# A change to a kernel

A Trainium2 kernel in raw Bass. Each change is traced through the code before it is run; then its result is given, and at the end why.

## The inputs

From the reference program:

~~~python
D_MODEL = 1024
BATCH = 1
SEQ = 512
DEPTH = 2
GRID_W = 64
CTX_LEN = 256
EXPAND = 2
D_INNER = EXPAND * D_MODEL
HG_HEAD_DIM = 128
HG_HEADS = D_INNER // HG_HEAD_DIM
HG_STREAMS = 5
FT_GROUPS = 8
FT_GROUP_DIM = D_INNER // FT_GROUPS
CHUNK = 64
N_MIXERS = 2
N_HGRN = (DEPTH + 1) // 2
N_FOURIER = DEPTH // 2
EPS = 1e-6
DEPTH_2 = 1
N_META = 16
D_RNN = 1024
N_RNN_HEADS = 4
RNN_HEAD_DIM = D_RNN // N_RNN_HEADS
RNN_CONV_WIDTH = 4
RG_LRU_C = 8.0
D_CONV = 1024
CONV_WIDTH = 31
D_FF = 2816
FFN_RESIDUAL_WEIGHT = 0.5
IN_SIZES = (D_RNN, D_RNN, D_CONV, D_CONV, D_MODEL, D_MODEL)
IN_TOTAL = sum(IN_SIZES)
IN_SPLITS = tuple(int(v) for v in np.cumsum(IN_SIZES)[:-1])
_drawn_inputs = setup_inputs
def setup_inputs(seed=0):
    out = dict(first_inputs(seed))
    for name, value in second_inputs(seed + 1).items():
        if name != "x":
            out[name + "_2"] = value
    return out
def setup_inputs(seed=0):
    import zlib
    import numpy as np
    out = dict(_drawn_inputs(seed))
    spreads = {}
    factors = {'ctx': 7.924,
     'c_ctx': 8.0,
     'ada_b': 4.779,
     'norm_g': 3.14,
     'hg_lb_logits': 6.511,
     'hg_norm_g': 4.358,
     'ffn1_norm_2': 6.461,
     'mix_norm_2': 6.388,
     'b_in_2': 9.824,
     'rnn_conv_b_2': 12.127,
     'rg_b_a_2': 61.123,
     'rg_b_x_2': 49.451,
     'conv_dw_b_2': 64.0,
     'conv_ln_g_2': 61.368,
     'conv_ln_b_2': 200.0,
     'conv_b_proj_2': 200.0,
     'ffn2_norm_2': 21.987,
     'final_norm_2': 21.067}
    for name, (base, spread) in spreads.items():
        noise = np.random.default_rng([zlib.crc32(name.encode()), seed]).standard_normal(out[name].shape)
        drawn = base * np.exp(spread * noise) if base else spread * noise
        out[name] = __import__('jax').numpy.asarray(drawn.astype(out[name].dtype))
    for name, factor in factors.items():
        out[name] = (out[name] * factor).astype(out[name].dtype)
    return out
~~~

## The kernel

This version passes the check below. Parts that the changes do not touch are left out, as marked.

~~~python
from contextlib import ExitStack
import numpy as np
import concourse.bass as bass
from concourse import mybir
F32 = mybir.dt.float32
F32R = mybir.dt.float32r
I32 = mybir.dt.int32
ALU = mybir.AluOpType
ACT = mybir.ActivationFunctionType
ds = bass.ds
P = 128
D = 1024
KD = D // P
E = 2048
HEADS = E // P
T = 512
TT = T // P
TC = 256
CT = TC // P
TA = TC + T
AT = TA // P
GROUPS = 8
META = 16
TM = META + T
HALF = TM // 2
DFF = 2816
FT = DFF // P
FF_GROUPS = (8, 8, 6)
DW = 31
# ... lines 30 to 35 stand in the diff
BF = 258
_sizes = [("c", 2 * KD), ("ada_b0", 16), ("gate_b", 16), ("ada_b1", 16), ("norm_g0", KD), ("norm_g1", KD),
          ("lb", 2 * 2 * HEADS), ("hg_g", 1), ("final_g", KD), ("ffn1_g", KD), ("mix_g", KD),
          ("b_in", 48), ("rw", RW * KD), ("rb", KD), ("b_a", KD), ("b_x", KD), ("lam", KD),
          ("dw", DW * KD), ("dwb", KD), ("ln_g", KD), ("ln_b", KD), ("cpb", KD), ("ffn2_g", KD),
          ("out_g", KD)]
VEC = {}
_at = 0
# ... lines 44 to 51 left out
class Own:
    def __init__(self, eng, sem):
        self.eng, self.sem, self.base, self.i, self.per, self.n = eng, sem, 0, 0, 0, 0
    def mark(self, instruction):
        instruction.then_inc(self.sem, 1)
        self.n += 1
    def wait(self, lag=0):
        self.eng.wait_ge(self.sem, self.i * self.per + self.base + self.n - lag)
# ... lines 60 to 62 left out
    def enter(self, i, per):
        self.base += self.n
        self.n, self.i, self.per = 0, i, per
    def leave(self, trips):
        assert self.n == self.per, f"{self.sem.name}: {self.n} signals an iteration, not {self.per}"
        self.base += trips * self.per
        self.n, self.i, self.per = 0, 0, 0
class Region:
    def __init__(self, nc, start):
        self.nc, self.at, self.start = nc, start, start
    def take(self, name, shape, dt=F32):
        size = int(np.prod(shape[1:])) * 4
        tensor = self.nc.alloc_sbuf_tensor_at(name, shape, dt, offset=self.at)
        self.at += (size + 31) // 32 * 32
        return tensor
    def over(self):
        return Region(self.nc, self.at)
def woven(t, at, size, n, first):
    wide = t.shape[2]
    step = n + (wide if first == 0 else -wide)
    return bass.AP(t, at + first * wide, [[2 * wide, P], [2 * n, size // (2 * n)], [step, 2], [1, n]])
def both(t, size, n, half):
    wide = t.shape[2]
    step = wide + (n if half == 0 else -n)
    return bass.AP(t, half * n, [[2 * wide, P], [step, 2], [2 * n, size // (2 * n)], [1, n]])
# ... lines 88 to 92 left out
def program(nc, wts, ada_in, gate_in, x_in, ctx_in, meta_in, vec_in, mask_in, ident_in, dft_in, chan_in, out):
    nblocks = wts.shape[0]
    with ExitStack() as top:
        def sem(name):
            return top.enter_context(nc.semaphore(name))
        g = Region(nc, (nc.sbuf_base + 63) // 64 * 64)
        w_raw = g.take("w_raw", [P, 2, BLK])
        w_hi = g.take("w_hi", [P, 2, BLK], F32R)
        w_lo = g.take("w_lo", [P, 2, BLK], F32R)
# ... lines 102 to 115 left out
        lbt = g.take("lbt", [P, 6, 2 * HEADS])
        rgc = g.take("rgc", [P, 8, KD])
        r = g.over()
        x0 = r.take("x0", [P, KD, T])
        xc = r.take("xc", [P, KD, TC])
        st_sum, st_sq = r.take("st_sum", [P, 2, T]), r.take("st_sq", [P, T])
        st_tmp, st_tmpc = r.take("st_tmp", [P, 2, T]), r.take("st_tmpc", [P, 3, TC])
        r_tail = r.over()
        r = g.over()
        y_hi = r.take("y_hi", [P, HEADS, T], F32R)
# ... lines 126 to 131 stand in the diff
        f_st = h.take("f_st", [P, 2, TA])
        v_st = h.take("v_st", [P, TA])
        z_st = h.take("z_st", [P, T])
        z_cur = h.take("z_cur", [P, T])
        Q = h.take("Q", [P, 2, T])
        K = h.take("K", [P, 2, TA])
        K_now = h.take("K_now", [P, 2, T])
        ksum = h.take("ksum", [P, T])
        f_tree = h.take("f_tree", [P, 2, TA])
        V = h.take("V", [P, AT, P])
        KT = h.take("KT", [P, 4, P])
        ST = h.take("ST", [P, TT, P])
        states = h.take("states", [P, 5, 2, P])
        osq, rt, ytmp = h.take("osq", [P, T]), h.take("rt", [P, T]), h.take("ytmp", [P, T])
        masks = h.take("masks", [P, LEVELS + 1, P], I32)
        gate_raw = h.take("gate_raw", [P, BLK])
        modulated = h.take("modulated", [P, 2, P])
        ada_raw = (r_tail.take("ada_raw0", [P, 4, BLK]), h_tail.take("ada_raw1", [P, 12, BLK]))
        ada_row = r_tail.take("ada_row", [2, 4, T])
        f = r.over()
        x1 = f.take("x1", [P, KD, T])
        n1 = {k: f.take(f"n1_{k}", [P, 2 if k == "tmp" else 1, T]) for k in ("sum", "sq", "tmp")}
        f_in = f.over()
        g_hi, g_lo = f.take("g_hi", [P, KD, T], F32R), f.take("g_lo", [P, KD, T], F32R)
        F_hi = f.take("F_hi", [P, TT, T], F32R)
        F_lo = f.take("F_lo", [P, TT, T], F32R)
        C_hi = f.take("C_hi", [P, 2, 2, 2, P], F32R)
        C_lo = f.take("C_lo", [P, 2, 2, 2, P], F32R)
        q = f_in.over()
# ... lines 161 to 166 left out
        raw = f.over()
# ... lines 168 to 172 left out
        b = g.over()
# ... lines 174 to 176 left out
        assert b.at <= r.at
        m = b.over()
# ... lines 179 to 181 left out
        m = b.over()
        a_hi, a_lo = m.take("a_hi", [P, KD, T], F32R), m.take("a_lo", [P, KD, T], F32R)
        gate = m.take("gate", [P, 2, KD, T])
        mk = m.over()
# ... lines 186 to 194 left out
        m = m.over()
        mg_hi, mg_lo = m.take("mg_hi", [P, KD, T], F32R), m.take("mg_lo", [P, KD, T], F32R)
        mt, centred_sq = m.take("mt", [P, 2, T]), m.take("centred_sq", [P, KD, T])
        m = b.over()
        fin = m.take("fin", [P, KD, T])
        ps = top.enter_context(nc.psum_tensor("ps", [P, 8, T], F32))
        w_loaded = [sem(f"w_loaded{s}") for s in range(2)]
        hi_ready = [sem(f"hi_ready{s}") for s in range(2)]
        lo_ready = [sem(f"lo_ready{s}") for s in range(2)]
        w_used = [sem(f"w_used{s}") for s in range(2)]
        vec_in_s, x_in_s, xc_in_s, const_in_s, dft_in_s, chan_in_s, x1_in_s, meta_in_s, out_s = [
            sem(n) for n in ("vec_loaded", "x_loaded", "ctx_loaded", "const_loaded", "dft_loaded",
                             "chan_loaded", "x1_loaded", "meta_loaded", "out_stored")]
        ident_in_s = sem("ident_loaded")
        ADA_LOADS = [(ada_raw[0][:], 0, 4), (ada_raw[1][:, 0:4], 4, 8), (ada_raw[1][:, 4:8], 8, 12),
                     (ada_raw[1][:, 8:12], 12, 16)]
        ada_part = sem("ada_part")
        ada_loaded = [sem(f"ada_loaded{n}") for n in range(len(ADA_LOADS))]
        gate_loaded, gate_used = sem("gate_loaded"), sem("gate_used")
        consts_set = sem("consts_set")
        small = {e: sem(f"small_{e}") for e in ("act", "dve")}
        own_s = {e: sem(f"own_{e}") for e in ("act", "dve")}
        ada_done, ada_copied = sem("ada_done"), sem("ada_copied")
        acc_free = sem("acc_free")
        pe_scan, act_scan, dve_scan = sem("pe_scan"), sem("act_scan"), sem("dve_scan")
        PE_SCAN, ACT_SCAN, DVE_SCAN = 18, 7, 11
        gates_ready = sem("gates_ready")
        k_grown, k_woven, tree_grown = sem("k_grown"), sem("k_woven"), sem("tree_grown")
# ... lines 223 to 228 stand in the diff
            return {k: sem(f"{tag}_{k}") for k in ("sum", "mean", "root", "tmp", "hi", "lo")}
        N0, N0C, N1, NFIN, NF1, NMIX, NF2, NOUT = [
            norm_sems(t) for t in ("n0", "n0c", "n1", "nfin", "nf1", "nmix", "nf2", "nout")]
        R0, R0C, RC, RF, RD1, RM, RD2 = [
            residual_sems(t) for t in ("r0", "r0c", "rc", "rf", "rd1", "rm", "rd2")]
        meta_scaled, meta_hi = sem("meta_scaled"), sem("meta_hi")
        ft_acc, pe_ft, act_ft, dve_ft = sem("ft_acc"), sem("pe_ft"), sem("act_ft"), sem("dve_ft")
        dft_split = {e: sem(f"dft_split_{e}") for e in ("act", "dve")}
        ffn = {}
        for f_ in ("f1", "f2"):
            sems = {k: sem(f"{f_}_{k}") for k in ("scaled", "gate", "up", "product", "hi", "lo")}
            ffn |= {f"{f_}{c}": (sems, n_ * 8) for n_, c in enumerate("abc")}
        RP = {t: {"res": sem(f"{t}_res")} for t in ("f1a", "f1b", "f2a", "f2b")}
        mx_acc, mx_act, mx_dve = sem("mx_acc"), sem("mx_act"), sem("mx_dve")
        ln_pe, ln_act, ln_dve = sem("ln_pe"), sem("ln_act"), sem("ln_dve")
        ln_norm, ln_silu, ln_hi, ln_lo = [sem(f"ln_{n}") for n in ("norm", "silu", "hi", "lo")]
        conv_done = sem("conv_done")
        YA = {"res": sem("projection_read")}
        mg_sum, mg_hi_s, mg_lo_s = sem("mg_sum"), sem("mg_hi_done"), sem("mg_lo_done")
# ... lines 248 to 251 left out
        def tree(l):
            if l == 0:
                return f_st[:]
            at = TA - (TA >> (l - 1))
            return f_tree[:, :, at:at + (TA >> l)]
# ... lines 257 to 260 left out
        class Stream:
            def __init__(self):
                self.base, self.i, self.per = 0, 0, 0
            def enter(self, i, per):
                self.i, self.per = i, per
            def leave(self, trips):
                self.base += trips * self.per
                self.i = self.per = 0
            def slot(self, k):
                return k % 2, self.i * (self.per // 2) + (self.base // 2 + k // 2)
            def wait_done(self, eng, k):
                s, use = self.slot(k)
                eng.wait_ge(w_used[s], use + 2)
        block = top.enter_context(nc.Block())
        @block.sync
        def _(sp):
# ... lines 277 to 280 left out
            with sp.Fori(0, nblocks // 2) as i:
                for s in range(2):
                    sp.wait_ge(lo_ready[s], i + 1)
                    sp.dma_start(w_raw[:, s], wts[ds(i * 2 + s, 1)].rearrange("a p n -> p (a n)")
                                 ).then_inc(w_loaded[s], 16)
        @block.gpsimd
        def _(pool):
# ... lines 288 to 290 left out
            pool.wait_ge(gate_used, 1)
            pool.dma_start(gate_raw[:], gate_in[0:1].rearrange("a p n -> p (a n)")).then_inc(gate_loaded, 16)
            with pool.Fori(0, HEADS - 1) as i:
# ... lines 294 to 300 left out
                pool.wait_ge(gate_used, i + 2)
                pool.dma_start(gate_raw[:], gate_in[ds(i + 1, 1)].rearrange("a p n -> p (a n)")
                               ).then_inc(gate_loaded, 16)
            pool.wait_ge(gates_ready, HEADS)
            for l in range(LEVELS):
                if l:
                    pool.wait_ge(tree_grown, (HEADS - 1) * LEVELS + l)
# ... lines 308 to 310 left out
            pool.wait_ge(w_used[1], 3 * HEADS + 1)
            pool.dma_start(x1[:], x_in).then_inc(x1_in_s, 16)
            pool.wait_ge(y_cut, HEADS)
# ... lines 314 to 317 left out
            pool.wait_ge(NOUT["lo"], KD)
# ... lines 319 to 321 left out
        def _(pe):
            st = Stream()
            def three(outs, whi, wlo, xhi, xlo, start, stop):
                for n, (w, x) in enumerate(((whi, xhi), (whi, xlo), (wlo, xhi))):
                    for o, xp in zip(outs, x):
                        last = nc.tensor.matmul(o, w, xp, start=start and n == 0,
                                                stop=stop and n == 2)
                return last
            def take(k):
                s, use = st.slot(k)
                pe.wait_ge(lo_ready[s], use + 2)
                return s
            def tiles(s, outs, xs, ks, start, stop, first=0):
                for n, k in enumerate(ks):
                    c = slice((first + n) * P, (first + n + 1) * P)
                    last = three(outs, w_hi[:, s, c], w_lo[:, s, c], *xs(k),
                                 start=start and n == 0, stop=stop and n == len(ks) - 1)
                return last
            def whole(hi, lo, a=0, b=T):
                return lambda k: ([hi[:, k, a:b]], [lo[:, k, a:b]])
            def halved(hi, lo):
                return lambda k: ([hi[:, k, 0:HALF], hi[:, k, HALF:TM]],
                                  [lo[:, k, 0:HALF], lo[:, k, HALF:TM]])
# ... lines 345 to 360 left out
            pe.sem_inc(w_used[0], 1)
            pe.sem_inc(w_used[1], 1)
            pe.sem_inc(gate_used, 1)
# ... lines 364 to 381 left out
            def tile(t):
                return slice(t * P, (t + 1) * P)
            def as_cut(N, xs, earlier=0):
                def of(k):
                    pe.wait_ge(N["lo"], k + 1 + earlier)
                    return xs(k)
                return of
# ... lines 389 to 406 stand in the diff
                        s = take(k)
                        free(k)
                        xs = whole(h_hi, h_lo)
                        tiles(s, [ps[:, a]], as_cut(N0, xs) if j is None and k == 0 else xs, range(4), True, False)
                    elif part == "b":
                        xs = whole(h_hi, h_lo)
                        last = tiles(k % 2, [ps[:, a]], as_cut(N0, xs) if j is None and k == 0 else xs,
                                     range(4, 8), False, True, 4)
                        if k in (0, 4):
                            last.then_inc(w_used[k % 2], 1)
                    elif part == "c":
                        xs = whole(hc_hi, hc_lo, 0, TC)
                        tiles(k % 2, [ps[:, c, 0:TC]], as_cut(N0C, xs) if j is None and k == 1 else xs,
                              range(8), True, True
                              ).then_inc(w_used[k % 2], 1)
                    else:
                        free(k)
                        pe.wait_ge(gate_used, i + 2)
                        nc.tensor.matmul(ps[:, c, 2:4], modulated[:, 0], ones_h[:, 0:2], start=True, stop=True)
                        s = take(k)
                        nc.tensor.matmul(ps[:, c, 0:2], modulated[:, 1], ones_h[:, 0:2], start=True, stop=True
                                         ).then_inc(w_used[s], 1)
# ... lines 429 to 492 left out
                    if j is None:
                        return
                    act(6)
                    nc.tensor.matmul(ps[:, 5], ones_h[:], osq[:], start=True, stop=True).then_inc(pe_scan, 1)
                project(0, "a"); turn_v(range(CT, AT)); project(0, "b"); diagonal(); level(0)
                project(1, "a"); level(1); turn_v(range(CT)); project(1, "b"); level(2)
                project(1, "c"); level(3); project(2, "a"); level(4); project(2, "b"); level(5)
# ... lines 500 to 505 stand in the diff
            with pe.Fori(0, HEADS - 1) as j:
# ... lines 507 to 515 stand in the diff
                    for a in range(2):
                        o = bank2(2 * a) if n == TM else [ps[:, 2 * a]]
                        for q in range(nb):
                            s = take(a * nb + q)
                            if q == 0:
                                pe.wait_ge(R["res"], i * 2 + (done + a + 1))
# ... lines 522 to 533 stand in the diff
                def project(k):
                    if i is None:
                        return
                    s = take(k)
                    pe.wait_ge(ft_acc, i * 4 + (k + 1))
                    xs = whole(g_hi, g_lo)
                    tiles(s, [ps[:, k % 2]], as_cut(N1, xs) if j is None and k == 0 else xs, range(8), True, True
                          ).then_inc(w_used[s], 1)
# ... lines 542 to 550 left out
                def over_tokens(a):
# ... lines 552 to 555 left out
                    for t in range(TT):
                        last = three([ps[:, 6 + a]], u_hi[:, a, tile(t)], u_lo[:, a, tile(t)],
                                     [F_hi[:, t]], [F_lo[:, t]], t == 0, t == TT - 1)
                    last.then_inc(pe_ft, 1)
                def over_channels(m_):
# ... lines 561 to 564 left out
                    for part, c0, n in ((0, 0, BF), (1, 256, 256)):
                        for kk in range(2):
                            last = three([ps[:, 4 + 2 * m_ + part, 0:n]], C_hi[:, part, kk, m_],
                                         C_lo[:, part, kk, m_], [p_hi[:, kk, c0:c0 + n]],
# ... lines 569 to 581 left out
            residual(RF, KD // 2, 2, whole(y_hi, y_lo), T)
            def feed_forward(tags, before_, N, last_tag, n, x_, h_, late_mean):
                halves_ = n == TM
                inner = halved(*x_) if halves_ else whole(*x_, META, TM)
                hs = halved(*h_) if halves_ else whole(*h_, META, TM)
                arriving = as_cut(N, inner)
# ... lines 588 to 591 left out
                def one(S, i, before, xs):
                    st.enter(i, 2)
                    for k, reader in ((0, "scaled"), (1, "up")):
# ... lines 595 to 598 left out
                        tiles(s, o, inner if k else xs, range(KD), True, True).then_inc(w_used[s], 1)
                before_R = before_
                for tag, count in zip(tags, FF_GROUPS):
# ... lines 602 to 615 left out
                    residual(R, KD // 2, 1, as_cut(S, hs, before + 1), n, count)
# ... lines 617 to 621 left out
            with pe.Fori(0, KD // 2) as i:
                st.enter(i, 14)
                for k in range(14):
                    s = take(k)
                    if k in WIDE:
                        p_ = WIDE.index(k)
                        pe.wait_ge(mx_acc, i * 14 + 3 + (WIDE[p_ - 2] if p_ > 1 else WIDE[p_ - 2] - 14))
                        xs = halved(n_hi, n_lo) if k < 6 else whole(n_hi, n_lo, META, TM)
                        o = bank2(2 * (p_ % 2)) if k < 6 else [ps[:, 2 * (p_ % 2)]]
                        tiles(s, o, xs if k else as_cut(NMIX, xs), range(KD), True, True).then_inc(w_used[s], 1)
# ... lines 632 to 636 left out
                    for m_ in range(2):
                        last = tiles(s, bank2(4 + 2 * m_), halved(xr_hi, xr_lo), range(2), True, True, 2 * m_)
                    last.then_inc(w_used[s], 1)
# ... lines 640 to 642 left out
            residual(YA, 2, 1, whole(a_hi, a_lo), T)
# ... lines 644 to 648 left out
            residual(YA, 1, 1, whole(a_hi, a_lo), T, done=4)
# ... lines 650 to 653 left out
            residual(YA, 1, 1, whole(a_hi, a_lo), T, done=6)
            residual(YA, KD // 2, 1, as_cut({"lo": ln_lo}, whole(n_hi, n_lo)), T, done=8)
            pe.wait_ge(YA["res"], 2 * KD + 2)
            residual(RM, KD // 2, 1, as_cut({"lo": mg_lo_s}, whole(mg_hi, mg_lo)), T)
# ... lines 658 to 661 left out
        def _(act):
# ... lines 663 to 665 left out
            def cut(k):
                s, use = st.slot(k)
                act.wait_ge(w_loaded[s], use * 16 + 16)
                act.wait_ge(w_used[s], use + 1)
                run(w_hi[:, s], w_raw[:, s], ACT.Copy).then_inc(hi_ready[s], 1)
            def after(k):
                st.wait_done(act, k)
                cut(k + 2)
# ... lines 674 to 678 left out
            def norm_hi(N, hi, tmp, shift):
                for k in range(KD):
                    act.wait_ge(N["tmp"], k + 1)
                    run(hi(k), tmp(k), ACT.Identity, bias=shift(k)).then_inc(N["hi"], 1)
# ... lines 683 to 707 left out
            root(N0, ps[:, 6], st_sq[:])
            cut(0)
            cut(1)
            norm_hi(N0, lambda k: h_hi[:, k], lambda k: st_tmp[:, k % 2], lambda k: ada0[:, k, 0:1])
            root(N0C, ps[:, 6, 0:TC], st_tmpc[:, 2])
            norm_hi(N0C, lambda k: hc_hi[:, k], lambda k: st_tmpc[:, k % 2], lambda k: ada0[:, k, 1:2])
            def act_head(i, j, f):
                def pe(n):
# ... lines 716 to 726 stand in the diff
                    else:
                        after(k)
                def stage(k):
                    if k != 4:
                        refill(k)
                    if i is None:
                        return
                    a, c = ps[:, Z_BANK if k == 4 else k % 2], ps[:, 2 + k % 2]
# ... lines 735 to 738 left out
                    elif k < 3:
# ... lines 740 to 744 left out
                    elif k == 3:
                        if j is not None:
                            pe(5)
                        run(v_st[:, TC:TA], a, ACT.Copy)
                        run(v_st[:, 0:TC], c[:, 0:TC], ACT.Copy).then_inc(acc_free, 1)
                    elif k == 4:
# ... lines 751 to 757 left out
                def copy(n, dst, src):
                    if j is not None:
                        pe(n)
                        run(dst, src, ACT.Copy).then_inc(act_scan, 1)
                def weave(l):
# ... lines 763 to 770 left out
                    run(K_now[:, l % 2], woven(K, TC, T, 2 ** l, 0), ACT.Copy).then_inc(k_woven, 1)
# ... lines 772 to 776 left out
                    if j is not None:
                        pe(18)
                        run(rt[:], ps[:, 5], ACT.Sqrt, bias=eps[:]).then_inc(act_scan, 1)
                def cut_output():
                    if f is not None:
                        act.wait_ge(y_ready, f + 1)
                        run(row(y_hi, f), ytmp[:], ACT.Copy).then_inc(y_hi_ready, 1)
# ... lines 784 to 809 stand in the diff
            st.enter(0, 6)
            act_head(1, 0, None)
            st.leave(1)
            with act.Fori(0, HEADS - 2) as f:
# ... lines 814 to 820 stand in the diff
            def residual(R, trips, nb, src, sq, sums, ahead=True, done=0):
                def one(i):
                    for a in range(2):
                        for q in range(nb):
                            if ahead or not isinstance(i, int):
                                after(a * nb + q)
                        if sums:
# ... lines 828 to 832 left out
                    st.leave(trips)
                else:
                    with act.Fori(0, trips - 1) as i:
                        st.enter(i, 2 * nb)
                        one(i)
                    st.leave(trips - 1)
                    one_last = trips - 1
# ... lines 840 to 850 stand in the diff
            root(N1, ps[:, 6], n1["sq"][:, 0])
            norm_hi(N1, lambda k: g_hi[:, k], lambda k: n1["tmp"][:, k % 2], lambda k: ada1[:, k, 0:1])
            act.wait_ge(dft_in_s, 16)
            run(F_hi[:], F_raw[:], ACT.Copy).then_inc(dft_split["act"], 1)
            act.wait_ge(chan_in_s, 16)
            run(C_hi[:], C_raw[:], ACT.Copy).then_inc(dft_split["act"], 1)
            act.wait_ge(dft_split["dve"], 2)
            def act_group(i, j):
# ... lines 859 to 862 left out
                def stage(k):
# ... lines 864 to 870 left out
                    if k < 2:
                        run(u_st[:, k], ps[:, k % 2], ACT.Copy).then_inc(ft_acc, 1)
                    else:
                        run(zf_st[:, k - 2], ps[:, k % 2], ACT.Silu).then_inc(ft_acc, 1)
                def hi(n, dst, src):
                    if j is not None:
                        pe(n)
                        run(dst, src, ACT.Copy).then_inc(act_ft, 1)
                def tail(m_):
# ... lines 880 to 882 left out
                    run(o_sb[:], ps[:, 5 + 2 * m_, 0:256], ACT.Copy).then_inc(act_ft, 1)
                    dve(5 + 2 * m_)
                    run(row(y_hi, j * 2 + m_), yg[:], ACT.Copy).then_inc(act_ft, 1)
                if i is not None:
                    after(0)
                hi(1, u_hi[:, 0], ps[:, 4])
                hi(1, u_hi[:, 1], ps[:, 5])
# ... lines 890 to 893 left out
                hi(2, p_hi[:, 0], ps[:, 6])
                hi(3, p_hi[:, 1], ps[:, 7])
# ... lines 896 to 911 left out
            def raw_residual(R, N, trips, nb, src, hi, gain, sq):
                for i in range(trips):
                    st.enter(0, 2 * nb)
                    for a in range(2):
# ... lines 916 to 919 left out
                        run(hi(m_), src(m_), ACT.Identity, bias=zero[:], scale=gain(m_)).then_inc(N["hi"], 1)
# ... lines 921 to 924 left out
            run(xg_hi[:, :, 0:META], meta_g[:], ACT.Copy).then_inc(meta_hi, 1)
# ... lines 926 to 934 left out
            def feed_forward(tags, last_R, n, last, gated, product, hi, aside):
                c0 = TM - n
                def one(S, j, before, passed):
# ... lines 938 to 944 left out
                    run(row(hi, i)[:, c0:TM], product[:, 0:n], ACT.Copy).then_inc(S["hi"], 1)
# ... lines 946 to 962 left out
            with act.Fori(0, KD // 2) as i:
# ... lines 964 to 989 left out
                for a in range(2):
                    dve(2 + a)
                    run(xr_hi[:, a], xr[:, a], ACT.Copy).then_inc(mx_act, 1)
# ... lines 993 to 1016 left out
                for a in range(2):
                    dve(9 + a)
                    run(row(a_hi, i * 2 + a), yst[:, a], ACT.Copy).then_inc(mx_act, 1)
# ... lines 1020 to 1039 left out
            for a in range(2):
                after(a)
                for k in range(4 * a, 4 * a + 4):
# ... lines 1043 to 1045 left out
                    run(n_hi[:, k, 0:T], cv[:, k], ACT.Copy).then_inc(ln_hi, 1)
            st.leave(1)
            with act.Fori(0, KD // 2) as i:
                st.enter(i, 2)
                for a in range(2):
                    after(a)
                    act.wait_ge(mg_sum, i * 2 + (a + 1))
                    run(row(mg_hi, i * 2 + a), mt[:, a], ACT.Copy).then_inc(mg_hi_s, 1)
# ... lines 1054 to 1063 left out
        def _(dve):
# ... lines 1065 to 1068 left out
            def cut(k):
                s, use = st.slot(k)
                dve.wait_ge(hi_ready[s], use + 1)
                tt(w_lo[:, s], w_raw[:, s], w_hi[:, s].bitcast(F32), ALU.subtract).then_inc(lo_ready[s], 1)
            def after(k):
                cut(k + 2)
# ... lines 1075 to 1082 left out
            def norm_apply(N, src, gain, shift, tmp, rt_, hi, lo, inverted=False):
# ... lines 1084 to 1086 left out
                for k in range(KD + 1):
                    if k < KD:
                        if k > 1:
                            dve.wait_ge(N["lo"], k - 1)
                        stt(tmp(k), src(k), gain(k), rt_, ALU.mult, ALU.mult).then_inc(N["tmp"], 1)
                    if k:
                        dve.wait_ge(N["hi"], k)
                        stt(lo(k - 1), tmp(k - 1), shift(k - 1), hi(k - 1).bitcast(F32), ALU.add, ALU.subtract
                            ).then_inc(N["lo"], 1)
# ... lines 1096 to 1112 left out
            for tag in ("f1a", "f2a"):
                dve.sem_inc(ffn[tag][0]["scaled"], 1)
                dve.sem_inc(ffn[tag][0]["up"], 1)
                dve.sem_inc(ffn[tag][0]["lo"], 1)
# ... lines 1117 to 1123 left out
            lb = vec[:, VEC["lb"]:VEC["lb"] + 4 * HEADS].rearrange("p (n c) -> p n c", n=2)
            own.link(tt(lbt[:, 0], lb[:, 0], lb[:, 1], ALU.max))
            tt(lbt[:, 1:3], lb, lbt[:, 0:1].broadcast_to([P, 2, 2 * HEADS]), ALU.subtract).then_inc(consts_set, 1)
# ... lines 1127 to 1161 left out
            cut(0)
            cut(1)
# ... lines 1164 to 1171 left out
            norm_apply(N0, lambda k: x0[:, k], lambda k: scale[:, 0, k:k + 1], lambda k: ada0[:, k, 0:1],
                       lambda k: st_tmp[:, k % 2], st_sq[:], lambda k: h_hi[:, k], lambda k: h_lo[:, k], inverted=True)
            norm_apply(N0C, lambda k: xc[:, k], lambda k: scale[:, 1, k:k + 1], lambda k: ada0[:, k, 1:2],
                       lambda k: st_tmpc[:, k % 2], st_tmpc[:, 2], lambda k: hc_hi[:, k], lambda k: hc_lo[:, k])
            dve.wait_ge(const_in_s, 16)
            def dve_head(i, j, f):
                def pe(n):
                    dve.wait_ge(pe_scan, j * PE_SCAN + n)
# ... lines 1180 to 1187 stand in the diff
                    s, use = st.slot(5)
                    dve.wait_ge(gate_loaded, i * 16 + 16)
                    dve.wait_ge(w_loaded[s], use * 16 + 16)
                    dve.wait_ge(w_used[s], use - 1)
                    for n in range(KD):
                        for a, raw in enumerate((gate_raw[:], w_raw[:, s])):
                            src = raw[:, n * P:(n + 1) * P]
                            if n == 0:
# ... lines 1196 to 1201 left out
                            else:
                                last.then_inc((gate_used, lo_ready[s])[a], 1)
                def prepare():
# ... lines 1205 to 1210 left out
                    for d in range(2):
                        own.mark(ts(f_st[:, d], f_st[:, d], lbt[:, 5, ds(i + d * HEADS, 1)],
                                    lbt[:, 4, ds(i + d * HEADS, 1)], ALU.mult, ALU.add))
# ... lines 1214 to 1225 left out
                def merge(l):
# ... lines 1227 to 1233 left out
                    def grow(t, t0, size, half):
                        m0, m_ = t0 // (2 * n), size // (2 * n)
                        by = [prev[:, d, m0:m0 + m_, (1 - half) ^ d] for d in range(2)]
                        return tt(both(t, size, n, half), both(t, size, n, half), paired(*by, n), ALU.mult)
# ... lines 1238 to 1276 left out
                def cut_output():
                    if f is not None:
                        dve.wait_ge(y_hi_ready, f + 1)
                        tt(row(y_lo, f), ytmp[:], row(y_hi, f).bitcast(F32), ALU.subtract).then_inc(y_cut, 1)
# ... lines 1281 to 1288 left out
                        after(4)
                        after(5)
                        prepare()
                    invert_root()
                    gate_output()
                    cut_output()
                    return
# ... lines 1296 to 1319 stand in the diff
                next_block(5)
            st.enter(0, 6)
            dve_head(0, None, None)
            st.leave(1)
            st.enter(0, 6)
            dve_head(1, 0, None)
            st.leave(1)
            with dve.Fori(0, HEADS - 2) as f:
                st.enter(f, 6)
                own.enter(f, PER["head"])
# ... lines 1330 to 1339 stand in the diff
                def one(i, cuts):
                    for a in range(2):
                        for q in range(nb - 1):
                            if cuts:
                                after(a * nb + q)
                        st.wait_done(dve, a * nb + nb - 1)
                        m_ = i * 2 + (a + done)
# ... lines 1347 to 1358 left out
                st.leave(n_loop)
                if not ahead:
                    st.enter(0, 2 * nb)
                    one(trips - 1, False)
                    st.leave(1)
                if sums:
                    close_sums(R, N, *sums)
# ... lines 1366 to 1378 stand in the diff
                         vec[:, VEC["norm_g1"]:VEC["norm_g1"] + KD], ALU.add, ALU.mult))
            norm_apply(N1, lambda k: x1[:, k], lambda k: scale[:, 2, k:k + 1], lambda k: ada1[:, k, 0:1],
                       lambda k: n1["tmp"][:, k % 2], n1["sq"][:, 0], lambda k: g_hi[:, k], lambda k: g_lo[:, k])
            dve.wait_ge(dft_split["act"], 1)
            tt(F_lo[:], F_raw[:], F_hi[:].bitcast(F32), ALU.subtract).then_inc(dft_split["dve"], 1)
            dve.wait_ge(dft_split["act"], 2)
            flat = "p a b c d -> p (a b c d)"
            tt(C_lo[:].rearrange(flat), C_raw[:].rearrange(flat), C_hi[:].rearrange(flat).bitcast(F32),
               ALU.subtract).then_inc(dft_split["dve"], 1)
            dve.wait_ge(dft_split["dve"], 2)
            def dve_group(i, j):
                def lo(n, dst, src, hi):
                    if j is not None:
                        dve.wait_ge(act_ft, j * 8 + n)
                        tt(dst, src, hi.bitcast(F32), ALU.subtract).then_inc(dve_ft, 1)
                def next_block(k):
                    if i is not None:
                        after(k)
                def mirror(m_):
# ... lines 1398 to 1402 left out
                    tt(yf[:, 1:256], e[:, 1:256], o_sb[:, 1:256], ALU.subtract)
# ... lines 1404 to 1408 left out
                    tt(row(y_lo, j * 2 + m_), yg[:], row(y_hi, j * 2 + m_).bitcast(F32), ALU.subtract
                       ).then_inc(dve_ft, 1)
                next_block(0)
                lo(1, u_lo[:, 0], ps[:, 4], u_hi[:, 0])
                lo(2, u_lo[:, 1], ps[:, 5], u_hi[:, 1])
                next_block(1)
                lo(3, p_lo[:, 0], ps[:, 6], p_hi[:, 0])
                lo(4, p_lo[:, 1], ps[:, 7], p_hi[:, 1])
                next_block(2)
                mirror(0)
                next_block(3)
# ... lines 1420 to 1430 left out
            def raw_residual(R, N, trips, nb, src, factor, gain, hi, lo, add):
                with dve.Fori(0, trips) as i:
                    st.enter(i, 2 * nb)
                    for a in range(2):
# ... lines 1435 to 1440 left out
                        dve.wait_ge(N["hi"], m_ + 1)
                        stt(lo(m_), src(m_), gain(m_), hi(m_).bitcast(F32), ALU.mult, ALU.subtract
                            ).then_inc(N["lo"], 1)
# ... lines 1444 to 1459 left out
            own.link(tt(xg_lo[:, :, 0:META], meta_g[:], xg_hi[:, :, 0:META].bitcast(F32), ALU.subtract))
# ... lines 1461 to 1476 left out
            def feed_forward(tags, last_R, N, n, last, rate_, gated, product, hi, lo, meanwhile):
                c0 = TM - n
                def one(S, j, before, aside, passed=0):
# ... lines 1480 to 1488 left out
                    dve.wait_ge(S["lo"], i + (before + 1))
# ... lines 1490 to 1494 left out
                    dve.wait_ge(S["hi"], i + (before + 1))
                    tt(row(lo, i)[:, c0:TM], product[:, 0:n], row(hi, i)[:, c0:TM].bitcast(F32),
                       ALU.subtract).then_inc(S["lo"], 1)
# ... lines 1498 to 1513 left out
            def final_norm(ks):
                def of():
                    for k in ks:
                        own.mark(stt(hb[:, k, META:TM], x1[:, k], col("final_g", k), n1["sq"][:, 0],
                                     ALU.mult, ALU.mult))
                    if ks[-1] == KD - 1:
# ... lines 1520 to 1530 left out
            with dve.Fori(0, KD // 2) as i:
# ... lines 1532 to 1539 left out
                def tap(a, t):
# ... lines 1541 to 1547 left out
                    elif t == 1:
# ... lines 1549 to 1571 left out
                for t in range(RW):
                    for a in range(2):
# ... lines 1574 to 1579 left out
                        elif t < RW - 1:
                            own.mark(stt(xr[:, a], src, w_, xr[:, a], ALU.mult, ALU.add))
                        elif a == 0:
# ... lines 1583 to 1587 left out
                for a in range(2):
                    actv(1 + a)
                    tt(xr_lo[:, a], xr[:, a], xr_hi[:, a].bitcast(F32), ALU.subtract).then_inc(mx_dve, 1)
# ... lines 1591 to 1619 left out
                for a in range(2):
                    actv(7 + a)
                    tt(row(a_lo, i * 2 + a), yst[:, a], row(a_hi, i * 2 + a).bitcast(F32), ALU.subtract
# ... lines 1623 to 1643 left out
            for k in range(KD):
                tt(cv[:, k], cv[:, k], ps[:, 6], ALU.subtract).then_inc(ln_dve, 1)
# ... lines 1646 to 1652 left out
            for a in range(2):
                gated(0, a, 6)
                for k in range(4 * a, 4 * a + 5):
                    if k < 4 * a + 4:
                        stt(cv[:, k], cv[:, k], col("ln_g", k), lroot, ALU.mult, ALU.mult).then_inc(ln_norm, 1)
                    if k > 4 * a:
                        dve.wait_ge(ln_hi, k)
                        tt(n_lo[:, k - 1, 0:T], cv[:, k - 1], n_hi[:, k - 1, 0:T].bitcast(F32), ALU.subtract
                           ).then_inc(ln_lo, 1)
            st.leave(1)
            with dve.Fori(0, KD // 2) as i:
                st.enter(i, 2)
                for a in range(2):
# ... lines 1666 to 1673 left out
                    tt(row(mg_lo, m_), mt[:, a], row(mg_hi, m_).bitcast(F32), ALU.subtract).then_inc(mg_lo_s, 1)
# ... lines 1675 to 1686 left out
            for k in range(KD):
                stt(fin[:, k], hb[:, k, META:TM], col("out_g", k), n2["sq"][:, 0, 0:T], ALU.mult, ALU.mult
                    ).then_inc(NOUT["lo"], 1)
def _cols(a):
    return np.asarray(a).reshape(-1, P).T
def _blocks(w, ks=None):
    w = np.asarray(w)
    k, m = w.shape[0] // P, w.shape[1] // P
    tiles = w.reshape(k, P, m, P).transpose(2, 1, 0, 3)
    groups, at = [], 0
    for n in ks or (KD,) * (k // KD):
        part = tiles[:, :, at:at + n]
        if n < KD:
            part = np.concatenate([part, np.zeros((m, P, KD - n, P), w.dtype)], axis=2)
        groups.append(part.reshape(m, P, BLK))
        at += n
    return groups
def _stream(i):
    out = []
    a1 = _blocks(i["ada_w"][1])[0]
    hg = _blocks(i["hg_w_in"][0])[0].reshape(5, HEADS, P, BLK)
    for h in range(HEADS):
        out += [*hg[:, h], a1[h]]
    wo = _blocks(i["hg_w_out"][0])
    out += [*wo[0][:EARLY], *wo[1][:EARLY]]
    for m in range(EARLY, KD):
        out += [wo[0][m], wo[1][m]]
    fi = _blocks(i["ft_w_in"][0])[0].reshape(2, HEADS, P, BLK)
# ... lines 1715 to 1719 left out
    def feed_forward(name):
        gu, down = _blocks(i[name + "_w_gu_2"][0])[0], _blocks(i[name + "_w_down_2"][0], FF_GROUPS)
        blocks, at = [], 0
        for n, d in zip(FF_GROUPS, down):
            for j in range(at, at + n):
                blocks += [gu[j], gu[FT + j]]
            blocks += list(d)
            at += n
        return blocks
    out += feed_forward("ffn1")
    wi = _blocks(i["w_in_2"][0])[0].reshape(6, KD, P, BLK)
# ... lines 1731 to 1746 left out
def _vectors(i):
    c = np.stack([_cols(i["c"][0]), _cols(i["c_ctx"])], axis=2).reshape(P, 2 * KD)
    lb = np.asarray(i["hg_lb_logits"]).reshape(2, 2, HEADS, P).transpose(3, 0, 1, 2).reshape(P, -1)
    b0, b1 = _cols(i["ada_b"][0]), _cols(i["ada_b"][1])
    parts = [c, b0[:, :16], b0[:, 16:], b1[:, 16:], b1[:, :16], _cols(i["norm_g"][0]), _cols(i["norm_g"][1]), lb,
# ... lines 1752 to 1757 left out
    return np.ascontiguousarray(np.concatenate(parts, axis=1))
# ... lines 1759 to 1773 left out
    return masks, np.eye(P, dtype=np.float32), np.ascontiguousarray(seq), np.ascontiguousarray(chan)
# ... lines 1775 to 1791 left out
~~~

## The check

Each version is built for the chip and then run in the instruction-level simulator with its race detector on. The run must end, and the outputs must be finite and agree with the reference within bounds. A version can fail by a data race, a semaphore race, a deadlock, NaN or inf, wrong values, a read of memory that it has not written, or a refusal by the build. The simulator fills memory that was never written with NaN and refuses most reads of bytes that still belong to an earlier tile.

## Change 1, to the kernel above

~~~diff
--- before.py
+++ after.py
@@ -30,6 +30,7 @@
 RW = 4
 EARLY = 4
 Z_BANK = 2
+LATE = 2
 EPS = 1e-6
 LEVELS = 7
 BLK = KD * P
@@ -126,6 +127,8 @@
         y_lo = r.take("y_lo", [P, HEADS, T], F32R)
         h = r.over()
         h_hi, h_lo = h.take("h_hi", [P, KD, T], F32R), h.take("h_lo", [P, KD, T], F32R)
+        kept = h.over()
+        kept_hi, kept_lo = [kept.take(f"kept_{n}", [P, EARLY, LATE * P], F32R) for n in ("hi", "lo")]
         hc_hi, hc_lo = h.take("hc_hi", [P, KD, TC], F32R), h.take("hc_lo", [P, KD, TC], F32R)
         h_tail = h.over()
         q_st = h.take("q_st", [P, T])
@@ -223,6 +226,7 @@
         y_ready, y_hi_ready = sem("y_ready"), sem("y_hi_ready")
         y_cut = sem("y_cut")
         z_taken = sem("z_taken")
+        kept_s, early_done = sem("kept_hi_done"), sem("early_done")
         def residual_sems(tag):
             return {k: sem(f"{tag}_{k}") for k in ("res", "sq", "add")}
         def norm_sems(tag):
@@ -389,18 +393,21 @@
             def pe_head(i, j):
                 def free(k):
                     pe.wait_ge(acc_free, i * 6 + (k + (1 if k else 0)))
-                def begin_output(k, part):
-                    xs = whole(y_hi, y_lo)
-                    if part == "a":
+                parts = iter([(k, n) for k in range(2 * EARLY) for n in range(2)])
+                def begin_output():
+                    k, n = next(parts)
+                    xs = as_cut({"lo": y_cut}, whole(y_hi, y_lo))
+                    if n == 0:
                         s = take(k)
                         pe.wait_ge(acc_free, HEADS * 6 + 2)
-                        tiles(s, [ps[:, k]], xs, range(4), True, False)
-                    elif part == "b":
-                        tiles(k % 2, [ps[:, k]], xs, range(4, 8), False, False, 4).then_inc(w_used[k % 2], 1)
+                    at, half = k // EARLY * KD, (KD - (LATE if k >= EARLY else 0)) // 2
+                    last = tiles(k % 2, [ps[:, k % EARLY]], xs, range(at + half * n, at + half * (n + 1)),
+                                 k < EARLY and n == 0, False, half * n)
+                    if n:
+                        last.then_inc(w_used[k % 2], 1)
                 def project(k, part):
                     if i is None:
-                        if k < EARLY:
-                            begin_output(k, part)
+                        begin_output()
                         return
                     a, c = Z_BANK if k == 4 else k % 2, 2 + k % 2
                     if part == "a":
@@ -500,6 +507,9 @@
                 project(2, "c"); level(6); project(3, "a"); turn_k(0); project(3, "b"); outer(0)
                 turn_k(1); project(3, "c"); outer(1); turn_k(2); project(4, "a"); outer(2)
                 project(4, "b"); output(); project(5, "ada"); norm()
+                if i is None:
+                    begin_output()
+                    begin_output()
             st.enter(0, 6)
             pe_head(0, None)
             st.leave(1)
@@ -507,9 +517,18 @@
                 st.enter(j, 6)
                 pe_head(j + 1, j)
             st.leave(HEADS - 1)
-            st.enter(0, EARLY)
+            st.enter(0, 2 * EARLY)
             pe_head(None, HEADS - 1)
             st.leave(1)
+            pe.wait_ge(kept_s, EARLY)
+            for n in range(LATE):
+                t = HEADS - LATE + n
+                pe.wait_ge(y_cut, t + 1)
+                for k in range(EARLY):
+                    last = three([ps[:, k]], kept_hi[:, k, n * P:(n + 1) * P], kept_lo[:, k, n * P:(n + 1) * P],
+                                 [y_hi[:, t]], [y_lo[:, t]], False, n == LATE - 1)
+                    if n == LATE - 1:
+                        last.then_inc(early_done, 1)
             def residual(R, trips, nb, xs, n, nk=KD, done=0):
                 with pe.Fori(0, trips) as i:
                     st.enter(i, 2 * nb)
@@ -522,12 +541,6 @@
                             tiles(s, o, xs, range(q * KD, q * KD + nk), q == 0, q == nb - 1
                                   ).then_inc(w_used[s], 1)
                 st.leave(trips)
-            st.enter(0, EARLY)
-            for k in range(EARLY):
-                s = take(k)
-                tiles(s, [ps[:, k]], as_cut({"lo": y_cut}, whole(y_hi, y_lo)), range(8, 16), False, True
-                      ).then_inc(w_used[s], 1)
-            st.leave(1)
             residual(RC, (KD - EARLY) // 2, 2, whole(y_hi, y_lo), T, done=EARLY)
             mean(N1, T, n1["sum"][:, 0])
             def pe_group(i, j):
@@ -716,11 +729,19 @@
                     act.wait_ge(pe_scan, j * PE_SCAN + n)
                 def dve(n):
                     act.wait_ge(dve_scan, j * DVE_SCAN + n)
+                def early_after(k):
+                    if i is not None or j is None:
+                        return
+                    st.wait_done(act, k)
+                    if EARLY <= k + 2 < 2 * EARLY:
+                        s, use = st.slot(k + 2)
+                        act.wait_ge(w_loaded[s], use * 16 + 16)
+                        run(kept_hi[:, k + 2 - EARLY], w_raw[:, s, BLK - LATE * P:BLK], ACT.Copy).then_inc(kept_s, 1)
+                    cut(k + 2)
                 def refill(k):
                     if i is None:
-                        if j is not None and k < EARLY:
-                            after(k)
-                    elif k == 3:
+                        return
+                    if k == 3:
                         s, _ = st.slot(5)
                         st.wait_done(act, k)
                         act.sem_inc(hi_ready[s], 1)
@@ -784,26 +805,34 @@
                 weave(0)
                 copy(1, V[:, CT:AT].rearrange("p t v -> p (t v)"), ps[:, 6])
                 stage(0)
+                early_after(0)
                 weave(1)
                 copy(5, V[:, 0:CT].rearrange("p t v -> p (t v)"), ps[:, 6, 0:TC])
                 weave(2)
                 weave(3)
                 stage(1)
+                early_after(1)
                 weave(4)
                 weave(5)
+                early_after(2)
                 weave(6)
                 stage(2)
+                early_after(3)
                 kt = KT[:].rearrange("p t v -> p (t v)")
                 copy(11, kt, ps[:, 6])
                 copy(13, kt, ps[:, 6])
                 stage(3)
+                early_after(4)
                 copy(15, kt[:, 0:2 * P], ps[:, 6, 0:2 * P])
                 cut_output()
+                early_after(5)
                 refill(4)
                 squares_of_output()
                 stage(4)
+                early_after(6)
                 stage(5)
                 root_of_output()
+                early_after(7)
             st.enter(0, 6)
             act_head(0, None, None)
             st.leave(1)
@@ -814,7 +843,7 @@
                 st.enter(f, 6)
                 act_head(f + 2, f + 1, f)
             st.leave(HEADS - 2)
-            st.enter(0, EARLY)
+            st.enter(0, 2 * EARLY)
             act_head(None, HEADS - 1, HEADS - 2)
             st.leave(1)
             act_head(None, None, HEADS - 1)
@@ -840,11 +869,8 @@
                     for a in range(2):
                         if sums:
                             square_one(R, one_last * 2 + a, src(one_last * 2 + a), sq, 2)
-            st.enter(0, EARLY)
             for k in range(EARLY):
-                after(k)
                 square_one(RC, k, x1[:, k], n1["sq"][:, 0], 2)
-            st.leave(1)
             residual(RC, (KD - EARLY) // 2, 2, lambda m_: row(x1, m_), n1["sq"][:, 0], True, done=EARLY)
             fetch_root()
             act.wait_ge(N1["sum"], 1)
@@ -1180,8 +1206,17 @@
                 def mine(n):
                     dve.wait_ge(dve_scan, j * DVE_SCAN + n)
                 def next_block(k):
-                    if i is not None or k < EARLY:
+                    if i is not None:
                         after(k)
+                def early_after(k):
+                    if i is not None:
+                        return
+                    if EARLY <= k + 2 < 2 * EARLY:
+                        s, use = st.slot(k + 2)
+                        dve.wait_ge(kept_s, k + 3 - EARLY)
+                        tt(kept_lo[:, k + 2 - EARLY], w_raw[:, s, BLK - LATE * P:BLK],
+                           kept_hi[:, k + 2 - EARLY].bitcast(F32), ALU.subtract)
+                    cut(k + 2)
                 def modulation():
                     if i is None:
                         return
@@ -1296,24 +1331,29 @@
                 merge(0)
                 merge(1)
                 next_block(0)
+                early_after(0)
                 merge(2)
                 merge(3)
+                early_after(1)
                 merge(4)
                 next_block(1)
                 merge(5)
+                early_after(2)
                 merge(6)
                 next_block(2)
+                early_after(3)
                 invert_root()
                 passed(0)
                 gate_output()
-                if i is None:
-                    next_block(3)
+                early_after(4)
                 mine(9)
                 passed(1)
                 cut_output()
                 take_z()
+                early_after(5)
                 mine(10)
                 passed(2)
+                early_after(6)
                 modulation()
                 next_block(4)
                 prepare()
@@ -1330,10 +1370,11 @@
                 dve_head(f + 2, f + 1, f)
             st.leave(HEADS - 2)
             own.leave(HEADS - 2)
-            st.enter(0, EARLY)
+            st.enter(0, 2 * EARLY)
             dve_head(None, HEADS - 1, HEADS - 2)
+            dve_head(None, None, HEADS - 1)
+            after(2 * EARLY - 1)
             st.leave(1)
-            dve_head(None, None, HEADS - 1)
             def residual(R, trips, nb, out_row, factor, n, sums, N=None, ahead=True, done=0):
                 if sums and not done:
                     open_sums(R, *sums)
@@ -1366,13 +1407,10 @@
             dve.wait_ge(x1_in_s, 16)
             sums = (n1["sum"][:, 0], n1["sq"][:, 0])
             open_sums(RC, *sums)
-            st.enter(0, EARLY)
             for k in range(EARLY):
-                st.wait_done(dve, k)
+                dve.wait_ge(early_done, k + 1)
                 stt(x1[:, k], ps[:, k], gates[:, k, 0:1], x1[:, k], ALU.mult, ALU.add).then_inc(RC["res"], 1)
-                after(k)
                 add_square(RC, k, *sums)
-            st.leave(1)
             residual(RC, (KD - EARLY) // 2, 2, lambda m_: row(x1, m_), lambda m_: row(gates, m_)[:, 0:1], T,
                      sums, N1, done=EARLY)
             own.link(stt(scale[:, 2], ada1[:, 8:16, 0:1].rearrange("p k n -> p (k n)"), 1.0,
~~~

### Trace

1. Hunks in order.
- `LATE = 2`.
- New SBUF aliases `kept_hi`, `kept_lo` `[P, 4, 256]`, placed at the offset of `hc_hi`.
- New semaphores `kept_s`, `early_done`.
- PE `begin_output()` now takes no arguments and draws `(k, n)` from `parts`. It touches banks 0-3, `w_used`, `acc_free`, `y_cut`. `project` calls it when `i is None`.
- Two more `begin_output()` calls at the end of the last `pe_head`.
- PE enters with 8 blocks, then multiplies the kept tiles with heads 14 and 15 and signals `early_done`. The former second pass over four blocks is removed.
- ACT gets `early_after(0..7)`, writing `kept_hi`. `refill` is reduced. The entry is 8 blocks and the later `after(k)` loop is gone.
- DVE gets `early_after(0..6)`, writing `kept_lo`, and then `after(7)`. The residual waits on `early_done`.

2. Space and aliasing. `kept_hi` is 4 * 256 * 4 = 4096 bytes a partition and so is `kept_lo`. Together they take 8192 bytes, which is exactly `hc_hi` (8 * 256 * 4). Does PE still read `hc_hi` when it is overwritten? The first write is in ACT `early_after(2)`, after `st.wait_done(act, k)` for block 2 of the last stage. PE signals that block after all of head 15's projections. The TensorE page of the Trainium skill says matmuls start and complete in program order. DVE's first `kept_lo` write waits for `kept_s` 1, which follows. The overlay is ordered. `x1` covers the first 16 KiB from the same base (`h_hi`), and the kept tensors start at 32 KiB, so the x1 load misses them.

3. Stream indices. `_stream` emits `wo[0][0..3]` and then `wo[1][0..3]`, so blocks 0-3 hold tiles 0-7 and blocks 4-7 hold tiles 8-15. For k=0: `at` 0, half 4, ranges 0-3 and 4-7. For k=4: `at` 8, half (8-2)//2 = 3, ranges 8-10 and 11-13 with `first` 0 and 3. Tiles 14 and 15 are the last 256 columns, `BLK - LATE * P:BLK`, and are multiplied with `t` = 14, 15. The coverage is complete.

4. Number of parts. `parts` has 16 entries. The project calls in `pe_head` are 0a, 0b, 1a, 1b, 1c, 2a, 2b, 2c, 3a, 3b, 3c, 4a, 4b and 5ada, which is 14. Two calls at the end make 16, so `next(parts)` never runs out.

5. `begin_output` run by hand at build time, in `pe_head(None, 15)`. Call 1, from `project(0, "a")`, draws (0, 0). The branch `if n == 0:` is taken, and `s = take(k)` binds `s` = 0. The wait on `acc_free` 98 follows. The code then reaches `last = tiles(s, [ps[:, k % EARLY]], xs, ...)`, which is outside the branch, and emits tiles 0-3 with start set.

6. Call 2, from `project(0, "b")`, draws (0, 1). The branch is skipped. Is `s` bound some other way? The only assignment in the function is `s = take(k)` at the deeper indentation, inside `if n == 0:`. Python therefore treats `s` as a local of `begin_output`. A new call starts with it unbound and keeps nothing from call 1. No `nonlocal` line appears, and one would not sit inside this fully printed function unseen. The old part "b" avoided the name by passing `k % 2` to `tiles`. The new body still uses `k % 2` for `w_used[k % 2]` but passes `s` to `tiles`. Evaluating that argument raises UnboundLocalError.

7. Can call 2 be avoided? `project` has `if i is None: begin_output(); return`, with no test of part. `pe_head(None, HEADS - 1)` is called outside any device loop, while the program is being built. `project(0, "b")` stands unconditionally in the same line as `project(0, "a")`, after `turn_v(range(CT, AT))`. The second call is made on every build.

8. Remaining places: the kept handshake. For k = 2..5 ACT waits on `w_loaded`, writes `kept_hi[:, 0..3]` with `kept_s` +1, then cuts. DVE waits for `kept_s` 1..4, subtracts, then cuts and raises `lo_ready`. SP reloads `w_raw` only after `lo_ready`, which follows both raw reads. These operands are SBUF fp32 and F32R on ACT and DVE, which is legal.

9. Deadlock check of the last head. Block 2 is taken before level 3, and its cuts need only block 0's use. Block 6 is taken before `output()`, and its cuts need block 4's use, before `outer(0)`. Block 7 is taken after `norm()`. Its DVE cut follows `cut_output`, whose ACT partner precedes ACT's `early_after(5)`. ACT's `early_after(6)` waits for block 6's second part, between output and norm, and `squares_of_output()` stands before it, so norm has its input. `y_cut` 14 is due from the previous head. No cycle shows in the printed order. The internal waits of `merge`, `weave` and `passed` are left out.

10. Hand-over. Blocks 8 and 9 are cut by `early_after(6)` and `early_after(7)` on ACT, and by `early_after(6)` and `after(7)` on DVE. All three engines leave with base advanced by 8, equal to the old 4 + 4. `early_done` rises to 4, and DVE waits for 1..4 before reading banks 0..3. PE touches bank 0 in `residual` only at `RC["res"]` 5. The initial count is left out.

11. Weighing. The storage, index, semaphore and bank changes hold where the lines are printed. The unbound `s` in step 6 does not depend on schedule: it is met on the second `begin_output()` call while the instruction stream is still being generated. Forecast: the kernel should never be built, with a Python error in `begin_output`. Of the listed outcomes, that belongs to a refusal by the build.

Verdict before the run: the build refuses it (chance of passing: 3 in 100).

### Result

The version passed the check.

## Why change 1 passed

A near version deadlocked:

~~~text
DeadlockException: Deadlock detected!
simulate(): machine quiescent with 12 timeline(s) still parked — deadlock:
  Core 0: PE waits for DVE, DVE waits for PE.
  The program has branches, so an instruction said to be still to come may never run.
  Core 0: PE is stuck at I-1188 (Matmult, kernel.py:330): y_cut (Sem142) is 14 and must be >= 15. DVE I-6854 (TensorTensor, kernel.py:1311) would add 1, but comes 13 instructions after I-6834, where DVE is stuck; 1 more instruction would add to it.
[cut]
~~~

From that version to this one (the hunks that bear on the fault; 4 others are left out):

~~~diff
--- before.py
+++ after.py
@@ -31,4 +31,5 @@
 EARLY = 4
 Z_BANK = 2
+LATE = 2
 EPS = 1e-6
 LEVELS = 7
@@ -400,7 +401,7 @@
                         s = take(k)
                         pe.wait_ge(acc_free, HEADS * 6 + 2)
-                    at = k // EARLY * KD
-                    ks = range(at, at + 4) if n == 0 else range(at + 4, min(at + 8, HEADS - 1))
-                    last = tiles(k % 2, [ps[:, k % EARLY]], xs, ks, k < EARLY and n == 0, False, 4 * n)
+                    at, half = k // EARLY * KD, (KD - (LATE if k >= EARLY else 0)) // 2
+                    last = tiles(k % 2, [ps[:, k % EARLY]], xs, range(at + half * n, at + half * (n + 1)),
+                                 k < EARLY and n == 0, False, half * n)
                     if n:
                         last.then_inc(w_used[k % 2], 1)
@@ -521,8 +522,12 @@
             st.leave(1)
             pe.wait_ge(kept_s, EARLY)
-            pe.wait_ge(y_cut, HEADS)
-            for k in range(EARLY):
-                three([ps[:, k]], kept_hi[:, k], kept_lo[:, k], [y_hi[:, HEADS - 1]], [y_lo[:, HEADS - 1]], False, True
-                      ).then_inc(early_done, 1)
+            for n in range(LATE):
+                t = HEADS - LATE + n
+                pe.wait_ge(y_cut, t + 1)
+                for k in range(EARLY):
+                    last = three([ps[:, k]], kept_hi[:, k, n * P:(n + 1) * P], kept_lo[:, k, n * P:(n + 1) * P],
+                                 [y_hi[:, t]], [y_lo[:, t]], False, n == LATE - 1)
+                    if n == LATE - 1:
+                        last.then_inc(early_done, 1)
             def residual(R, trips, nb, xs, n, nk=KD, done=0):
                 with pe.Fori(0, trips) as i:
~~~

The place most likely to break is the output work that PE interleaves into the last head. The rule comes from the code: on one in-order queue, PE must not wait for a cut that DVE can make only after later PE work.

`parts` hands (4, 1) to `project(3, "b")`, before `outer(0)`. For k = 4 to 7, `half` is (8 - 2) // 2 = 3, so the two parts read tiles 8-10 and 11-13. The largest `y_cut` wait is 14, reached after the loop's last `f` = 13. Tiles 14 and 15 wait after the head, at `pe.wait_ge(y_cut, t + 1)`.

The near version's second part was `range(at + 4, min(at + 8, HEADS - 1))`, tiles 12-14. Tile 14 needs `y_cut` 15, which comes from `cut_output` inside `dve_head(None, HEADS - 1, HEADS - 2)`. That call follows `passed(0)` and `mine(9)`. The message matches: PE waits for 15 with `y_cut` at 14, and the add is 13 instructions beyond I-6834, where DVE waits for PE. The message does not name DVE's wait; it is likely one on `pe_scan` for work behind the parked matmul.

Postponing two tiles (`LATE = 2`) instead of one removes the cycle. The simulator found none here; no chip run is shown.

The trace in hindsight. The forecast was wrong. Steps 5 and 6 misquote the call as passing `s`. The printed line is `last = tiles(k % 2, [ps[:, k % EARLY]], xs, range(at + half * n, at + half * (n + 1)),`. `s` is assigned by `s = take(k)` and never read in `begin_output`, so no UnboundLocalError can arise. Step 6 says the old part "b" avoided the name by passing `k % 2`; the new call passes the same thing. Rereading that one added line would have shown it. Step 7 is right that the second call always happens, but it carries no fault, and step 11 rests entirely on the misquote.

Step 9 holds the reason for the pass in "`y_cut` 14 is due from the previous head", with step 3's tile ranges. It did not say that 15 would close a cycle there, and so did not single it out as the thin margin. The counts in steps 2, 3, 4, 8 and 10 stand.

To carry over. When output accumulation is interleaved into the last stage of a pipeline, compare the highest produced-row count each early part waits for with what the previous stage has already signalled. Before claiming an unbound Python name, copy the argument list exactly from the diff.
